# A change to a kernel

A Trainium2 kernel in raw Bass. Each change is traced through the code before it is run; then its result is given, and at the end why.

## The inputs

From the reference program:

~~~python
D_MODEL = 1024
BATCH = 1
SEQ = 256
DEPTH = 2
N_A_LAYERS = DEPTH // 2
N_B_LAYERS = DEPTH - N_A_LAYERS
A_HEADS = 8
A_DK = 128
A_DV = 128
A_KEY_W = A_HEADS * A_DK
A_VAL_W = A_HEADS * A_DV
A_CONV_CH = 2 * A_KEY_W + A_VAL_W
A_IN_W = A_CONV_CH + A_VAL_W + 2 * A_HEADS
CONV_W = 4
CHUNK = 64
B_HEADS = 8
B_DH = 128
B_W = B_HEADS * B_DH
MOBA_BLOCK = 256
MOBA_TOPK = 3
Q_SUB = 32
N_BUCKETS = 32
MAX_DIST = 2048
EPS = 1e-6
N_MIXERS = 2
RET_HEADS = 4
RET_QK_DIM = D_MODEL // RET_HEADS
RET_V_DIM = 2 * D_MODEL // RET_HEADS
RET_QK_WIDTH = RET_HEADS * RET_QK_DIM
RET_WIDTH = RET_HEADS * RET_V_DIM
ROPE_BASE = 10000.0
ATT_HEADS = 16
ATT_HEAD_DIM = 2 * D_MODEL // ATT_HEADS
ATT_WIDTH = ATT_HEADS * ATT_HEAD_DIM
LEFT_CHUNKS = 8
BAND = (LEFT_CHUNKS + 1) * CHUNK
MAX_REL = 2 * CHUNK
N_RET_LAYERS = (DEPTH + 1) // 2
N_ATT_LAYERS = DEPTH // 2
_drawn_inputs = setup_inputs
def setup_inputs(seed=0):
    out = dict(first_inputs(seed))
    for name, value in second_inputs(seed + 1).items():
        if name != "x":
            out[name + "_2"] = value
    return out
def setup_inputs(seed=0):
    import zlib
    import numpy as np
    out = dict(_drawn_inputs(seed))
    spreads = {}
    factors = {'a_norm_g': 4.999,
     'a_out_norm_g': 8.0,
     'kv_norm_g': 8.0,
     'b_norm_g': 8.0,
     'rel_bias': 2.736,
     'final_norm_g': 4.723,
     'att_q_g_2': 7.877,
     'att_k_g_2': 7.725}
    for name, (base, spread) in spreads.items():
        noise = np.random.default_rng([zlib.crc32(name.encode()), seed]).standard_normal(out[name].shape)
        drawn = base * np.exp(spread * noise) if base else spread * noise
        out[name] = jnp.asarray(drawn.astype(out[name].dtype))
    for name, factor in factors.items():
        out[name] = (out[name] * factor).astype(out[name].dtype)
    return out
~~~

## The kernel

This version passes the check below. Parts that the changes do not touch are left out, as marked.

~~~python
import numpy as np
import concourse.bass as bass
from concourse import mybir
from contextlib import ExitStack
P = 128
S = 256
D = 1024
KT = D // P
HEADS = 8
DH = 128
EPS = 1e-6
F32 = mybir.dt.float32
# ... lines 13 to 19 left out
COLS = {}
# ... lines 21 to 24 left out
    COLS[_name] = _at
    _at += _n
N_COLS = _at
C_IDENT, C_CAUSAL, C_STRICT, C_ONEHOT, N_CONST = 0, 128, 256, 384, 640
LEVELS = 7
N_CHUNKS = 112
RAW = 3
UNITS = 4
# ... lines 33 to 42 left out
def two_blocks(nc, x_in, wts, ada_w, cols_in, const_in, lmask_in, w_ab, rel_b, rel_d, dtab, pos, out,
               scr_b, scr_d):
    ctx = ExitStack()
    with ctx:
        def sb(name, shape, dt=F32):
            return ctx.enter_context(nc.sbuf_tensor(name, shape, dt))
        def sem(name):
            return ctx.enter_context(nc.semaphore(name))
        raw = sb("raw", [P, RAW, KT, 256])
        whi = sb("whi", [P, UNITS, 4, 256], F32R)
        wlo = sb("wlo", [P, UNITS, 4, 256], F32R)
        hhi = sb("hhi", [P, KT, S], F32R)
        hlo = sb("hlo", [P, KT, S], F32R)
# ... lines 56 to 59 left out
        cols = sb("columns", [P, N_COLS])
        cst = sb("cst", [P, N_CONST])
        ones = sb("ones", [P, P])
        epsc = sb("epsc", [P, 2])
# ... lines 64 to 67 left out
        ident = cst[:, C_IDENT:C_IDENT + P]
        causal = cst[:, C_CAUSAL:C_CAUSAL + P]
        strict = cst[:, C_STRICT:C_STRICT + P]
# ... lines 71 to 81 left out
        qh, kh, zt = A(0, 8, S), A(2048, 8, S), A(4096, 8, S)
        vb = A(6144, 16, P)
        kdec, kbe = A(8192, 8, P), A(9216, 8, P)
        qkd = A(10240, 16, P)
        nt = A(12288, 16, P)
        tt = A(14336, 16, P)
        uu = A(16384, 16, P)
        hf_a, xsq_a = A(10240, 8, S), A(12288, 8, S)
        pre = A(14336, 6, 259)
        sq_a, rs_a = A(16384, 4, S), A(13312, 4, S)
        vsil = A(17920, 2, S)
        raw_a = A(12288, 4, S)
        st1, vn0, vn1, wt_ = A(12288, 8, P), A(13312, 8, P), A(14336, 8, P), A(2048, 8, P)
        osq, ors, oof = A(15360, 4, S), A(3072, 4, S), A(8192, 2, S)
        pp = ring[:, 0:1, :, :].rearrange("p a b c -> p (a b c)")[:, 0:1024].rearrange("p (a b) -> p a b", a=4)
        ee = ring[:, 1:2, :, :].rearrange("p a b c -> p (a b c)")[:, 0:512].rearrange("p (a b) -> p a b", a=4)
        ke = ring[:, 1:2, :, :].rearrange("p a b c -> p (a b c)")[:, 512:1024].rearrange("p (a b) -> p a b", a=4)
        r16 = sb("r16", [16, 2, S])
        rt16 = A(9216, 4, S, parts=16)
# ... lines 101 to 103 left out
        hc = sb("hc", [P, 5, 16])
# ... lines 105 to 122 left out
        sq4 = A(2048, 4, S)
        zs_c = A(6144, 8, S)
        fb = sb("fb", [16, 512])
        rcol = sb("rcol", [16, 1])
        ps = [ctx.enter_context(nc.psum_tensor(f"ps{i}", [P, 512], F32)) for i in range(8)]
        pj = [ps[0], ps[1]]
# ... lines 129 to 134 stand in the diff
        ab_in_sem = sem("ab_in")
        rel_in_sem = sem("rel_in")
        rel_d_in_sem = sem("rel_d_in")
        lmask_in_sem = sem("lmask_in")
        pos_in_sem = sem("pos_in")
        dtab_in_sem = sem("dtab_in")
        ones_ok_sem = sem("ones_ok")
        w_units_sem = sem("w_units")
        hi_ok_sem = sem("hi_ok")
        lo_ok_sem = sem("lo_ok")
        sq_ok_sem = sem("sq_ok")
        ss_ok_sem = sem("ss_ok")
        ss_read_sem = sem("ss_read")
# ... lines 148 to 151 left out
        dve_own_sem = sem("dve_own")
        ab_ok_sem = sem("ab_ok")
        rows_ok_sem = sem("rows_ok")
        scan_ok_sem = sem("scan_ok")
        rowsT_ok_sem = sem("rowsT_ok")
        bcol_ok_sem = sem("bcol_ok")
        conv_ok_sem = sem("conv_ok")
        qk_raw_sem = sem("qk_raw")
        qk_sq_sem = sem("qk_sq")
        qk_ok_sem = sem("qk_ok")
        vsil_ok_sem = sem("vsil_ok")
        vT_ok_sem = sem("vT_ok")
# ... lines 164 to 168 left out
        nt_ok_sem = sem("nt_ok")
        kT_ok_sem = sem("kT_ok")
        kcol_ok_sem = sem("kcol_ok")
# ... lines 172 to 187 left out
        egb_sem = sem("egb")
# ... lines 189 to 196 left out
        mask_ok_sem = sem("mask_ok")
# ... lines 198 to 205 left out
        pT_ok_sem = sem("pT_ok")
        pT_v_sem = sem("pT_v")
        fin_rope_sem = sem("fin_rope")
        rope_ok_sem = sem("rope_ok")
        sd_ok_sem = sem("sd_ok")
        out_ok_sem = sem("out_ok")
# ... lines 212 to 217 stand in the diff
        bank_free = [sem(f"bank_free{i}") for i in range(2)]
        block = ctx.enter_context(nc.Block())
        @block.sync
        def _(sp):
            sp.dma_start(x[:, 0:4, :], x_in[:, 0:4, :]).then_inc(x_in_sem, 16)
            sp.dma_start(x[:, 4:8, :], x_in[:, 4:8, :]).then_inc(x_in_sem, 16)
            sp.dma_start(cols[:, :], cols_in).then_inc(cols_in_sem, 16)
            for c in range(N_CHUNKS):
                if c >= RAW:
                    sp.wait_ge(lo_ok_sem, max(2 * (c - RAW) + 2, 0))
                sp.dma_start(raw[:, c % RAW, :, :].rearrange("p a b -> p (a b)"), wts[c]).then_inc(raw_in[c % RAW], 16)
                if c == 0:
                    sp.dma_start(cst[:, :], const_in).then_inc(const_in_sem, 16)
# ... lines 231 to 244 left out
            for b in range(2):
                sp.wait_ge(bank_free[b], N_JOBS // 2)
# ... lines 247 to 249 left out
        def _(pool):
            pool.memset(ones[:, :], 1.0).then_inc(ones_ok_sem, 1)
            pool.memset(epsc[:, 0:1], EPS).then_inc(ones_ok_sem, 1)
            pool.memset(epsc[:, 1:2], 1.0).then_inc(ones_ok_sem, 1)
            pool.memset(pre[:, :, 0:3], 0.0).then_inc(ones_ok_sem, 1)
            pool.memset(fb[0:8, 256:512], NEG).then_inc(ones_ok_sem, 1)
            pool.memset(rt16[:, 3, :], 1.0).then_inc(ones_ok_sem, 1)
            pool.wait_ge(lmask_in_sem, 16)
# ... lines 258 to 263 stand in the diff
                pool.tensor_tensor(b, b, sil[:, :].unsqueeze(2).to_broadcast([P, KT, P]), ALU.mult).then_inc(ada_step_sem, 1)
                pool.wait_ge(ada_step_sem, 3 * u + 1)
                pool.tensor_tensor(b[:, 0:4, :], b[:, 0:4, :], b[:, 4:8, :], ALU.add).then_inc(ada_step_sem, 1)
                pool.wait_ge(ada_step_sem, 3 * u + 2)
                pool.tensor_tensor(b[:, 0:2, :], b[:, 0:2, :], b[:, 2:4, :], ALU.add).then_inc(ada_step_sem, 1)
                pool.wait_ge(ada_step_sem, 3 * u + 3)
                if u >= 6:
                    pool.wait_ge(ada_used_sem, u - 5)
                pool.tensor_tensor(ada_sum[:, u % 6, :], b[:, 0, :], b[:, 1, :], ALU.add).then_inc(ada_mul_sem, 1)
            pool.wait_ge(bias_sb_sem, 1)
            pool.dma_start(scr_b.rearrange("p h t -> h p t"), fb[0:8, :].unsqueeze(1).to_broadcast([8, P, 512])).then_inc(scr_out_sem, 16)
# ... lines 275 to 285 left out
            pool.tensor_scalar(fb[:, 0:127], fb[:, 127:254], 0.0, fb[:, 127:128], ALU.mult, ALU.add).then_inc(boot_sem, 1)
            pool.tensor_scalar(fb[:, 384:512], fb[:, 255:383], 0.0, fb[:, 383:384], ALU.mult, ALU.add).then_inc(boot_sem, 1)
            pool.wait_ge(boot_sem, 2)
            pool.dma_start(scr_d.rearrange("p h t -> h p t"), fb[:, :].unsqueeze(1).to_broadcast([16, P, 512])).then_inc(scr_out_sem, 16)
# ... lines 290 to 294 left out
            for h0 in range(0, 16, 8):
                pool.dma_start(bias_d[:, h0:h0 + 8, 0:256], bass.AP(scr_d.tensor, 127 + 512 * h0, [[16 * 512 - 1, P], [512, 8], [1, 256]])).then_inc(bias_ok_sem, 16)
                pool.dma_start(bias_d[:, h0:h0 + 8, 256:384], bass.AP(scr_d.tensor, 255 + 512 * h0, [[16 * 512 - 1, P], [512, 8], [1, 128]])).then_inc(bias_ok_sem, 16)
# ... lines 298 to 301 left out
        def _(pe):
            own_ss = [0]
            def mm(o, l, r, start, stop, skip=True):
                return pe.matmul(o, l, r, start=start, stop=stop, skip_group_check=skip)
            def job(J, form, hi, lo, ready=None):
                bank = v2(pj[J % 2])
                pe.wait_ge(bank_free[J % 2], J // 2)
                cs = chunks_of(J)
                for n, c in enumerate(cs):
                    for half in range(2):
                        unit = 2 * c + half
                        pe.wait_ge(lo_ok_sem, unit + 1)
                        for kk in range(4):
                            k = 4 * half + kk
                            kx = 8 * n + k
                            if ready is not None and k % 2 == 0 and n == 0:
                                pe.wait_ge(h_ok_sem, ready + k // 2 + 1)
                            for t in range(2):
                                w = slice(t * P, t * P + P)
                                for a, (ws, hs) in enumerate(((whi, hi), (whi, lo), (wlo, hi))):
                                    first = n == 0 and k == 0 and t == 0 and a == 0
                                    last = n == len(cs) - 1 and k == KT - 1 and a == 2
                                    if form == "T":
                                        m = mm(bank[:, t, :], ws[:, unit % UNITS, kk, w], hs[:, kx, :], first, last)
                                    else:
                                        m = mm(bank[:, t, :], hs[:, kx, w], ws[:, unit % UNITS, kk, :], first, last)
                        m.then_inc(w_units_sem, 1)
            def sums(src, n, width, cnt_sem, cnt):
                pe.wait_ge(ss_read_sem, own_ss[0])
                for t in range(n):
                    if cnt_sem is not None:
                        pe.wait_ge(cnt_sem, cnt(t))
                    m = mm(ssb[:, 0:width], ones[:, :], src(t), t == 0, t == n - 1)
                m.then_inc(ss_ok_sem, 1)
                own_ss[0] += 1
            def ada(n):
                pe.wait_ge(mod_ok_sem, n)
                for u in range(6 * n, 6 * n + 6):
                    pe.wait_ge(ada_mul_sem, u + 1)
                    mm(ps[7][:, u % 6:u % 6 + 1], ada_sum[:, u % 6, :], ones[:, 0:1], True, True).then_inc(ada_used_sem, 1)
            pe.wait_ge(ones_ok_sem, 6)
            sums(lambda t: xsq_a[:, t, :], 8, S, sq_ok_sem, lambda t: t // 2 + 1)
            pe.wait_ge(const_in_sem, 16)
            def turn_values(i):
                pe.wait_ge(vsil_ok_sem, i + 1)
                pe.wait_ge(vb_ok_sem, i)
# ... lines 348 to 358 stand in the diff
                        m = mm(ps[3][0:16, 0:S], A(6144, 8, 16)[:, k, :], hf_a[:, k, :], k == 0, k == KT - 1)
# ... lines 360 to 401 stand in the diff
                    b = ps[2 + g]
                    if lv:
                        pe.wait_ge(t_ok_sem, max(4 * (lv - 1) + g + 1, 0))
                    for m4 in range(4):
                        blk = 4 * g + m4
# ... lines 407 to 412 stand in the diff
                        pe.wait_ge(u_ok_sem, max(4 * (lv - 1) + g + 1, 0))
                    pe.wait_ge(pe_v_sem, 4 * lv + g + 1)
# ... lines 415 to 420 stand in the diff
                    pe.wait_ge(t_ok_sem, k + 1)
                    pe.wait_ge(u_ok_sem, max(k - 1, 0))
# ... lines 423 to 428 stand in the diff
                    h = 4 * g + n
                    m = mm(ps[2 + g][:, n * P:n * P + P], uu[:, h, :], vb[:, h, :], True, True)
                m.then_inc(un_ok_sem, 1)
            for g in range(2):
                for n in range(4):
                    h = 4 * g + n
                    m = mm(ps[4 + g][:, n * P:n * P + P], kbe[:, h, :], uu[:, 8 + h, :], True, True)
                m.then_inc(wt_ok_sem, 1)
            for g in range(2):
                pe.wait_ge(vn_ok_sem, g + 1)
                for n in range(4):
                    h = 4 * g + n
                    m = mm(ps[6 + g][:, n * P:n * P + P], kdec[:, h, :], vn0[:, h, :], True, True)
# ... lines 442 to 450 left out
            pe.wait_ge(egb_sem, 2)
            for i in range(4):
# ... lines 453 to 461 left out
                sums(lambda t: osq[:, 2 * (i % 2):2 * (i % 2) + 2, :], 1, 512, o_sq_sem, lambda t: i + 1)
# ... lines 463 to 465 left out
            def x_sums(n):
                sums(lambda t: xsq[:, t, :], 8, S, sq_ok_sem, lambda t: 4 * n + t // 2 + 1)
# ... lines 468 to 567 left out
        def _(act):
            ss_n = [0]
            def ln_exp_set():
                act.add_instruction(mybir.InstLoadActFuncSet(name=nc.get_next_instruction_name(), act_func_set_id=6, ins=[], outs=[]))
            def high(c):
                if c >= N_CHUNKS:
                    return
                for half in range(2):
                    unit = 2 * c + half
                    act.wait_ge(raw_in[c % RAW], 16 * (c // RAW + 1))
                    act.wait_ge(w_units_sem, max(unit + 1 - UNITS, 0))
                    act.wait_ge(lo_ok_sem, max(unit + 1 - UNITS, 0))
                    act.activation(whi[:, unit % UNITS, :, :], raw[:, c % RAW, 4 * half:4 * half + 4, :], ACT.Copy).then_inc(hi_ok_sem, 1)
            def at_job(J):
                for c in chunks_of(J):
                    high(c + 1)
                act.wait_ge(w_units_sem, 2 * chunks_of(J)[-1] + 2)
            def bank(J):
                return v2(pj[J % 2])
            def bank_taken(e, J):
                e.wait_ge(bank_free[J % 2], J // 2 + 1)
            def rsqrt(dst, width, scale):
                ss_n[0] += 1
                act.wait_ge(ss_ok_sem, ss_n[0])
                act.activation(dst, ssb[:, 0:width] if len(dst.shape) == 2 else v2(ssb), ACT.Ln, scale=scale, bias=epsc[:, 0:1]).then_inc(ss_read_sem, 1)
                act.wait_ge(ss_read_sem, ss_n[0])
                act.activation(dst, dst, ACT.Exp, scale=-0.5).then_inc(rs_ok_sem, 1)
            def split_h(prep, src, dst):
                for t in range(4):
                    act.wait_ge(hf_ok_sem, 8 * prep + 2 * t + 2)
                    act.activation(dst[:, 2 * t:2 * t + 2, :], src[:, 2 * t:2 * t + 2, :], ACT.Copy).then_inc(hh_ok_sem, 1)
            def square_x(J0):
                for n in range(4):
                    J = J0 + n
                    for c in chunks_of(J):
                        high(c + 1)
# ... lines 604 to 607 left out
                act.activation(xsq_a[:, 2 * t:2 * t + 2, :], x[:, 2 * t:2 * t + 2, :], ACT.Square).then_inc(sq_ok_sem, 1)
            ln_exp_set()
            act.wait_ge(ones_ok_sem, 6)
            rsqrt(rs_a[:, 0, :], S, 1.0 / D)
            high(0)
            split_h(0, hf_a, hhi)
# ... lines 614 to 660 stand in the diff
                    act.activation(pp[:, g, :], ps[2 + g][:, 0:256], ACT.Copy).then_inc(pe_v_sem, 1)
# ... lines 662 to 667 stand in the diff
            for g in range(2):
                act.wait_ge(wt_ok_sem, g + 1)
                act.activation(wt_[:, 4 * g:4 * g + 4, :], v2(ps[4 + g], P), ACT.Copy).then_inc(wv_sem, 1)
            for g in range(2):
                act.wait_ge(vn1_ok_sem, g + 1)
                act.activation(vn1[:, 4 * g:4 * g + 4, :], v2(ps[2 + g], P), ACT.Copy).then_inc(vn1v_sem, 1)
            for i in range(4):
                p2 = slice(2 * (i % 2), 2 * (i % 2) + 2)
                act.wait_ge(o_ok_sem, i + 1)
                act.activation(osq[:, p2, :], v2(ps[4 + i % 2]), ACT.Square).then_inc(o_sq_sem, 1)
                act.wait_ge(o_split_sem, max(i - 1, 0))
                rsqrt(ors[:, p2, :], 512, 1.0 / DH)
            square_x(JOB_OUT_A)
            def attend(J0, pairs, soft0, v0, normed):
# ... lines 682 to 689 left out
                def turned(i):
                    for hh in range(2):
                        act.wait_ge(pT_ok_sem, 2 * (soft0 + i) + hh + 1)
                        act.activation(pt[:, hh, :], ps[5][:, 0:384], ACT.Copy).then_inc(pT_v_sem, 1)
# ... lines 694 to 696 left out
                for i in range(pairs):
# ... lines 698 to 703 left out
                    for k, (raw_, to) in enumerate(((qraw, qn), (kraw, kn))):
                        if k:
                            split_c(J + 1)
                        act.wait_ge(w_units_sem, 2 * chunks_of(J + k)[-1] + 2)
                        if normed:
                            act.activation(sqb[:, 2 * k:2 * k + 2, :], bank(J + k), ACT.Square).then_inc(qk_sq_sem, 1)
# ... lines 710 to 782 left out
        def _(dve):
            steps = [0]
            def own(ins):
                steps[0] += 1
                ins.then_inc(dve_own_sem, 1)
            rs_n = [0]
            def low(c):
                if c >= N_CHUNKS:
                    return
                for half in range(2):
                    unit = 2 * c + half
                    dve.wait_ge(hi_ok_sem, unit + 1)
                    dve.tensor_tensor(wlo[:, unit % UNITS, :, :], raw[:, c % RAW, 4 * half:4 * half + 4, :],
                                      whi[:, unit % UNITS, :, :].bitcast(F32), ALU.subtract).then_inc(lo_ok_sem, 1)
            def lows(J):
                for c in chunks_of(J):
                    low(c + 1)
            def sums_done(J):
                dve.wait_ge(w_units_sem, 2 * chunks_of(J)[-1] + 2)
            def bank(J):
                return v2(pj[J % 2])
            def next_rs():
                rs_n[0] += 1
                dve.wait_ge(rs_ok_sem, rs_n[0])
            def wide(v, n):
                return v.unsqueeze(1).to_broadcast([P, n, v.shape[-1]])
            def prepare(prep, gain, shift, f, rs, hi, lo):
                def lo_part(p):
                    dve.wait_ge(hh_ok_sem, 4 * prep + p + 1)
                    r = slice(2 * p, 2 * p + 2)
                    dve.tensor_tensor(lo[:, r, :], f[:, r, :], hi[:, r, :].bitcast(F32), ALU.subtract).then_inc(h_ok_sem, 1)
                dve.wait_ge(h_ok_sem, 4 * prep)
                for t in range(KT):
                    m = dve.scalar_tensor_tensor(out=f[:, t, :], in0=x[:, t, :], scalar=gain(t), in1=rs, op0=ALU.mult, op1=ALU.mult)
                    if shift is not None:
                        own(m)
                        dve.wait_ge(dve_own_sem, steps[0])
                        m = dve.tensor_scalar(f[:, t, :], f[:, t, :], shift(t), None, ALU.add)
# ... lines 821 to 824 left out
            def split_o(src, tile, n):
                dve.wait_ge(dve_own_sem, steps[0])
                r = slice(tile, tile + n)
                own(dve.tensor_copy(ohi[:, r, :], src))
                dve.wait_ge(dve_own_sem, steps[0])
                return dve.tensor_tensor(olo[:, r, :], src, ohi[:, r, :].bitcast(F32), ALU.subtract)
            dve.wait_ge(cols_in_sem, 16)
            next_rs()
            low(0)
            prepare(0, lambda t: col("a_norm", t), None, hf_a, rs_a[:, 0, :], hhi, hlo)
            def conv(i, k, dst):
                dve.wait_ge(qk_ok_sem, 2 * i)
                for t in range(2):
                    tile = 8 * k + 2 * i + t
                    u = pre[:, 2 * k + t, :]
                    own(dve.tensor_scalar(dst[:, t, :], u[:, 3:259], col("conv", 4 * tile + 3), None, ALU.mult))
                    for j in (2, 1, 0):
                        dve.wait_ge(dve_own_sem, steps[0])
                        m = dve.scalar_tensor_tensor(out=dst[:, t, :], in0=u[:, j:j + S], scalar=col("conv", 4 * tile + j), in1=dst[:, t, :], op0=ALU.mult, op1=ALU.add)
                        if j:
                            own(m)
                    m.then_inc(conv_ok_sem, 1)
            def take_mod(i):
                dve.wait_ge(ada_used_sem, 6 * i + 6)
                a0 = COLS["ada_b"] + 6 * i
                dve.tensor_tensor(mod[:, 6 * i:6 * i + 6], ps[7][:, 0:6], cols[:, a0:a0 + 6], ALU.add).then_inc(mod_ok_sem, 1)
            def take_values(i):
                dve.wait_ge(vT_ok_sem, i + 1)
                for n in range(4):
# ... lines 854 to 869 stand in the diff
                        dve.wait_ge(ab_ok_sem, 1)
                        own(dve.tensor_scalar(rt16[:, 0, :], ps[3][0:16, 0:S], cols[0:16, COLS["rows"]:COLS["rows"] + 1], None, ALU.add))
                        dve.wait_ge(dve_own_sem, steps[0])
# ... lines 873 to 937 stand in the diff
                    dve.copy_predicated(T, lmask[:, lv, :].rearrange("p (a b) -> p a b", b=n), ps[2 + g][:, 256:512].rearrange("p (a b) -> p a b", b=n)).then_inc(t_ok_sem, 1)
            for g in range(2):
                dve.wait_ge(st_ok_sem, g + 1)
                dve.tensor_copy(st1[:, 4 * g:4 * g + 4, :], v2(ps[6 + g], P)).then_inc(stv_sem, 1)
            for i in range(4):
                p2 = slice(2 * (i % 2), 2 * (i % 2) + 2)
                next_rs()
                dve.wait_ge(o_split_sem, i)
                own(dve.scalar_tensor_tensor(out=oof[:, :, :], in0=v2(ps[4 + i % 2]), scalar=col("a_out"), in1=ors[:, p2, :], op0=ALU.mult, op1=ALU.mult))
                dve.wait_ge(dve_own_sem, steps[0])
                own(dve.tensor_tensor(oof[:, :, :], oof[:, :, :], zt[:, 2 * i:2 * i + 2, :], ALU.mult))
                split_o(oof[:, :, :], 2 * i, 2).then_inc(o_split_sem, 1)
            def add_x(J0, gate=None):
                for n in range(4):
# ... lines 952 to 954 left out
                    if gate is None:
                        dve.tensor_tensor(x[:, 2 * n:2 * n + 2, :], bank(J), x[:, 2 * n:2 * n + 2, :], ALU.add).then_inc(bank_free[J % 2], 1)
                    else:
# ... lines 958 to 960 left out
                        m.then_inc(bank_free[J % 2], 1)
            def attend(J0, pairs, soft0, bias, normed, modded):
# ... lines 963 to 973 left out
                def scale_p(i):
                    for hh in range(2):
# ... lines 976 to 978 left out
                        dve.wait_ge(dve_own_sem, steps[0])
# ... lines 980 to 1102 left out
            dve.wait_ge(dve_own_sem, steps[0])
# ... lines 1104 to 1109 left out
def shape_tables():
# ... lines 1111 to 1123 left out
    for lv in range(LEVELS):
# ... lines 1125 to 1134 left out
        dtab[:, h, 256:384] = full[P:, P:]
    inv = (1.0 / (np.float32(10000.0) ** (np.arange(0, 256, 2, dtype=np.float32) / np.float32(256)))).astype(np.float32)
    return cst, lmask.reshape(P, LEVELS * 64), dtab, inv
def laid_out(z):
    def split(w, rows0, cols0):
        return w[rows0:rows0 + D, cols0:cols0 + 256].reshape(KT, P, 256).transpose(1, 0, 2).reshape(P, KT * 256)
# ... lines 1141 to 1148 stand in the diff
        chunks.append(split(z["b_w_in"][0], 0, 256 * i))
        chunks.append(split(z["w_kv"], 0, 256 * i))
        chunks.append(split(z["b_w_in"][0], 0, 1024 + 256 * i))
        chunks.append(split(z["w_kv"], 0, 1024 + 256 * i))
    for n in range(4):
        chunks.append(split(z["b_w_out"][0], 0, 256 * n))
    w = z["ret_w_in_2"][0]
    for h in range(4):
        for c0 in (256 * h, 1024 + 256 * h, 4096 + 512 * h, 4096 + 512 * h + 256, 2048 + 512 * h, 2048 + 512 * h + 256):
            chunks.append(split(w, 0, c0))
# ... lines 1159 to 1175 left out
    rows = np.zeros((P, 2), np.float32)
    rows[0:8, 0] = z["a_dt_bias"][0]
    rows[0:8, 1] = z["a_log"][0]
    conv = z["a_conv_w"][0].reshape(4, 24, P).transpose(2, 1, 0).reshape(P, 96)
    cols = np.concatenate([down(z["a_norm_g"][0]), down(z["kv_norm_g"]), down(z["b_norm_g"][0]), down(z["final_norm_g"]),
# ... lines 1181 to 1211 left out
~~~

## The check

Each version is built for the chip and then run in the instruction-level simulator with its race detector on. The run must end, and the outputs must be finite and agree with the reference within bounds. A version can fail by a data race, a semaphore race, a deadlock, NaN or inf, wrong values, a read of memory that it has not written, or a refusal by the build. The simulator fills memory that was never written with NaN and refuses most reads of bytes that still belong to an earlier tile.

## Change 1, to the kernel above

~~~diff
--- before.py
+++ after.py
@@ -129,6 +129,8 @@
         ssb = ps[2]
         def v2(b, w=S):
             return b[:, :].rearrange("p (a b) -> p a b", b=w)
+        def group_banks(g):
+            return (ps[0], ps[1], ps[7], ps[2]) if g % 2 else (ps[3], ps[4], ps[5], ps[6])
         x_in_sem = sem("x_in")
         cols_in_sem = sem("cols_in")
         const_in_sem = sem("const_in")
@@ -212,6 +214,7 @@
         xn_ok_sem = sem("xn_ok")
         ce_sem = sem("ce")
         boot_sem = sem("boot")
+        tt_ok_sem = sem("tt_ok")
         rowsv_sem = sem("rowsv")
         raw_in = [sem(f"raw_in{i}") for i in range(RAW)]
         ada_in = [sem(f"ada_in{i}") for i in range(2)]
@@ -258,6 +261,9 @@
             for lv in range(LEVELS):
                 pool.tensor_copy(lmask[:, lv, :].rearrange("p (a b) -> p a b", a=4),
                                  mask_in[:, 64 * lv:64 * lv + 64].unsqueeze(1).to_broadcast([P, 4, 64])).then_inc(mask_ok_sem, 1)
+            pool.wait_ge(const_in_sem, 16)
+            pool.wait_ge(conv_ok_sem, 24)
+            pool.tensor_copy(tt[:, :, :], ident.unsqueeze(1).to_broadcast([P, 16, P])).then_inc(tt_ok_sem, 1)
             def ada_unit(u):
                 b = ring[:, u % 2, :, :]
                 pool.wait_ge(ada_in[u % 2], 16 * (u // 2 + 1))
@@ -348,11 +354,21 @@
                 for n in range(4):
                     m = pe.transpose(ps[3][:, n * P:n * P + P], vsil[:, n // 2, (n % 2) * P:(n % 2) * P + P], ident)
                 m.then_inc(vT_ok_sem, 1)
+            def key_sums(i):
+                sums(lambda t: sq_a[:, 2:4, :], 1, 512, qk_sq_sem, lambda t: 2 * i + 2)
             for i in range(4):
-                job(4 * i, "T", hhi, hlo, ready=0 if i == 0 else None)
+                job(3 * i, "T", hhi, hlo, ready=0 if i == 0 else None)
+                if i:
+                    key_sums(i - 1)
+                if i == 1:
+                    pe.wait_ge(scan_ok_sem, 1)
+                    for c in range(2):
+                        for r in range(2):
+                            m = pe.transpose(ps[5][:, c * 32 + 16 * r:c * 32 + 16 * r + 16], r16[:, r, c * P:c * P + P], ident[0:16, 0:16])
+                    m.then_inc(rowsT_ok_sem, 1)
                 if i:
                     turn_values(i - 1)
-                job(4 * i + 1, "T", hhi, hlo)
+                job(3 * i + 1, "T", hhi, hlo)
                 if i == 0:
                     pe.wait_ge(ab_in_sem, 16)
                     for k in range(KT):
@@ -360,42 +376,59 @@
                     m.then_inc(ab_ok_sem, 1)
                     pe.wait_ge(rel_in_sem, 16)
                     mm(ps[4][0:8, 0:S], A(8192, 8, parts=32), onehot, True, True).then_inc(bias_ps_sem, 1)
-                job(4 * i + 2, "T", hhi, hlo)
+                job(3 * i + 2, "T", hhi, hlo)
                 sums(lambda t: sq_a[:, 0:2, :], 1, 512, qk_sq_sem, lambda t: 2 * i + 1)
-                job(4 * i + 3, "T", hhi, hlo)
-                if i == 0:
-                    pe.wait_ge(scan_ok_sem, 1)
-                    for c in range(2):
-                        for r in range(2):
-                            m = pe.transpose(ps[5][:, c * 32 + 16 * r:c * 32 + 16 * r + 16], r16[:, r, c * P:c * P + P], ident[0:16, 0:16])
-                    m.then_inc(rowsT_ok_sem, 1)
-                sums(lambda t: sq_a[:, 2:4, :], 1, 512, qk_sq_sem, lambda t: 2 * i + 2)
+            job(12, "T", hhi, hlo)
+            key_sums(3)
             turn_values(3)
+            z_step = [0]
+            def z_part():
+                s = z_step[0]
+                z_step[0] += 1
+                J, unit, kk = 13 + s // 8, 26 + s // 4, s % 4
+                if s % 8 == 0:
+                    pe.wait_ge(bank_free[J % 2], J // 2)
+                if kk == 0:
+                    pe.wait_ge(lo_ok_sem, unit + 1)
+                k = s % 8
+                for t in range(2):
+                    for a, (ws, hs) in enumerate(((whi, hhi), (whi, hlo), (wlo, hhi))):
+                        m = mm(v2(pj[J % 2])[:, t, :], ws[:, unit % UNITS, kk, t * P:t * P + P], hs[:, k, :],
+                               k == 0 and t == 0 and a == 0, k == KT - 1 and a == 2)
+                if kk == 3:
+                    m.then_inc(w_units_sem, 1)
             pe.wait_ge(qk_ok_sem, 8)
+            def keys_turned(c, b0, b1):
+                for h in range(8):
+                    m = pe.transpose((b0 if h < 4 else b1)[:, (h % 4) * P:(h % 4) * P + P], kh[:, h, c * P:c * P + P], ident)
+                m.then_inc(kT_ok_sem, 1)
+            pe.wait_ge(ss_read_sem, own_ss[0])
+            keys_turned(1, ps[2], ps[7])
             pe.wait_ge(vb_ok_sem, 4)
             groups = [(0, 0), (0, 4), (1, 0), (1, 4)]
             for g, (c, h0) in enumerate(groups):
-                pe.wait_ge(nt_ok_sem, g)
+                if g == 1:
+                    pe.wait_ge(kcol_ok_sem, 1)
+                    pe.wait_ge(bank_free[0], 7)
+                    pe.wait_ge(bank_free[1], 6)
+                if g > 1:
+                    pe.wait_ge(nt_ok_sem, max(g - 1, 0))
                 sc = slice(c * P, c * P + P)
+                gb = group_banks(g)
                 for n in range(4):
                     h = h0 + n
                     o = slice(n * P, n * P + P)
-                    mm(ps[3][:, o], ident[0:16, h:h + 1].to_broadcast([16, P]), r16[:, 0, sc], True, True)
-                    mm(ps[4][:, o], ident[0:16, 8 + h:9 + h].to_broadcast([16, P]), r16[:, 1, sc], True, True)
-                    mm(ps[5][:, o], kh[:, h, sc], kh[:, h, sc], True, True)
-                    m = mm(ps[6][:, o], kh[:, h, sc], qh[:, h, sc], True, True)
+                    mm(gb[0][:, o], ident[0:16, h:h + 1].to_broadcast([16, P]), r16[:, 0, sc], True, True)
+                    mm(gb[1][:, o], ident[0:16, 8 + h:9 + h].to_broadcast([16, P]), r16[:, 1, sc], True, True)
+                    mm(gb[2][:, o], kh[:, h, sc], kh[:, h, sc], True, True)
+                    m = mm(gb[3][:, o], kh[:, h, sc], qh[:, h, sc], True, True)
                 m.then_inc(delta_in_sem, 1)
-            for c in range(2):
-                for h0 in (0, 4):
-                    b = ps[7 if h0 else 2]
-                    pe.wait_ge(kcol_ok_sem, c)
-                    if h0 == 0:
-                        pe.wait_ge(ss_read_sem, own_ss[0])
-                    for n in range(4):
-                        m = pe.transpose(b[:, n * P:n * P + P], kh[:, h0 + n, c * P:c * P + P], ident)
-                m.then_inc(kT_ok_sem, 1)
+            pe.wait_ge(nt_ok_sem, 3)
+            keys_turned(0, ps[5], ps[6])
+            pe.wait_ge(nt_ok_sem, 4)
+            for _ in range(3):
+                z_part()
             pe.wait_ge(kcol_ok_sem, 2)
-            pe.wait_ge(nt_ok_sem, 4)
             for lv in range(LEVELS):
                 n = 1 << lv
                 for g in range(4):
@@ -407,6 +440,7 @@
                         T = tt[:, blk, :].rearrange("p (a two b) -> p a two b", two=2, b=n)[:, :, 0, :]
                         m = mm(b[:, m4 * 64:m4 * 64 + 64], nt[:, blk, :], T if lv else ident.rearrange("p (a two) -> p a two", two=2)[:, :, 0], m4 == 0, True)
                     m.then_inc(p_ok_sem, 1)
+                z_part()
                 for g in range(4):
                     b = ps[2 + g]
                     if lv:
@@ -415,6 +449,7 @@
                     for m4 in range(4):
                         m = mm(b[:, 256 + m4 * 64:256 + m4 * 64 + 64], uu[:, 4 * g + m4, :] if lv else ident, pp[:, g, m4 * 64:m4 * 64 + 64], m4 == 0, True)
                     m.then_inc(tp_ok_sem, 1)
+                z_part()
                 for g in range(4):
                     b = ps[6 + g % 2]
                     k = 4 * lv + g
@@ -423,6 +458,7 @@
                     for m4 in range(4):
                         m = pe.transpose(b[:, m4 * P:m4 * P + P], tt[:, 4 * g + m4, :], ident)
                     m.then_inc(ut_ok_sem, 1)
+                z_part()
             pe.wait_ge(u_ok_sem, 28)
             for g in range(2):
                 for n in range(4):
@@ -614,47 +650,53 @@
             act.wait_ge(cols_in_sem, 16)
             act.activation(sil[:, :], cols[:, COLS["cond"]:COLS["cond"] + KT], ACT.Silu).then_inc(sil_ok_sem, 1)
             for i in range(4):
-                for k in range(4):
-                    J = 4 * i + k
+                for k in range(3):
+                    J = 3 * i + k
                     at_job(J)
-                    if k < 3:
-                        act.wait_ge(conv_ok_sem, max(6 * (i - 1) + 2 * k + 2, 0))
-                        act.activation(pre[:, 2 * k:2 * k + 2, 3:259], bank(J), ACT.Copy).then_inc(bank_free[J % 2], 1)
-                    else:
-                        act.activation(zt[:, 2 * i:2 * i + 2, :], bank(J), ACT.Silu).then_inc(bank_free[J % 2], 1)
-                    if k in (1, 2):
+                    act.wait_ge(conv_ok_sem, max(6 * (i - 1) + 2 * k + 2, 0))
+                    act.activation(pre[:, 2 * k:2 * k + 2, 3:259], bank(J), ACT.Copy).then_inc(bank_free[J % 2], 1)
+                    if k == 0 and i:
+                        rsqrt(rs_a[:, 2:4, :], 512, 1.0)
+                    if k:
                         r = slice(2 * k - 2, 2 * k)
                         act.wait_ge(conv_ok_sem, 6 * i + 2 * k)
                         act.activation(raw_a[:, r, :], raw_a[:, r, :], ACT.Silu).then_inc(qk_raw_sem, 1)
                         act.wait_ge(qk_raw_sem, 2 * i + k)
                         act.activation(sq_a[:, r, :], raw_a[:, r, :], ACT.Square).then_inc(qk_sq_sem, 1)
-                    if k == 2 and i == 0:
-                        ln_exp_set()
-                        act.wait_ge(rows_ok_sem, 1)
-                        act.activation(rt16[:, 1, :], rt16[:, 1, :], ACT.Exp, scale=-1.0).then_inc(rowsv_sem, 1)
-                        act.activation(rcol[:, :], cols[0:16, COLS["rows"] + 1:COLS["rows"] + 2], ACT.Exp)
-                        act.wait_ge(rowsv_sem, 1)
-                        act.activation(rt16[:, 1, :], rt16[:, 1, :], ACT.Ln, bias=epsc[0:16, 1:2]).then_inc(rowsv_sem, 1)
-                        act.wait_ge(rows_ok_sem, 2)
-                        act.activation(r16[:, 1, :], r16[:, 1, :], ACT.Exp).then_inc(scan_ok_sem, 1)
-                    if k == 3:
-                        act.wait_ge(conv_ok_sem, 6 * i + 6)
-                        act.activation(vsil[:, :, :], vsil[:, :, :], ACT.Silu).then_inc(vsil_ok_sem, 1)
-                        ln_exp_set()
-                        rsqrt(rs_a[:, 0:2, :], 512, 1.0)
-                        rsqrt(rs_a[:, 2:4, :], 512, 1.0)
+                if i == 0:
+                    ln_exp_set()
+                    act.wait_ge(rows_ok_sem, 1)
+                    act.activation(rt16[:, 1, :], rt16[:, 1, :], ACT.Exp, scale=-1.0).then_inc(rowsv_sem, 1)
+                    act.activation(rcol[:, :], cols[0:16, COLS["rows"] + 1:COLS["rows"] + 2], ACT.Exp)
+                    act.wait_ge(rowsv_sem, 1)
+                    act.activation(rt16[:, 1, :], rt16[:, 1, :], ACT.Ln, bias=epsc[0:16, 1:2]).then_inc(rowsv_sem, 1)
+                    act.wait_ge(rows_ok_sem, 2)
+                    act.activation(r16[:, 1, :], r16[:, 1, :], ACT.Exp).then_inc(scan_ok_sem, 1)
+                act.wait_ge(conv_ok_sem, 6 * i + 6)
+                act.activation(vsil[:, :, :], vsil[:, :, :], ACT.Silu).then_inc(vsil_ok_sem, 1)
+                ln_exp_set()
+                rsqrt(rs_a[:, 0:2, :], 512, 1.0)
+            at_job(12)
+            rsqrt(rs_a[:, 2:4, :], 512, 1.0)
             act.wait_ge(rowsT_ok_sem, 1)
             act.wait_ge(bcol_ok_sem, 1)
             act.activation(hc[:, 2, 8:16], hc[:, 0, 8:16], ACT.Exp).then_inc(ce_sem, 1)
+            act.activation(zt[:, 0:2, :], bank(12), ACT.Silu).then_inc(bank_free[0], 1)
+            ln_exp_set()
             for g in range(4):
                 act.wait_ge(e_pre_sem, g + 1)
                 act.activation(ee[:, :, :], ee[:, :, :], ACT.Exp).then_inc(e_ok_sem, 1)
                 if g >= 2:
                     act.wait_ge(nt_ok_sem, g)
-                    act.activation(pp[:, 0:2, :], v2(ps[3]), ACT.Exp).then_inc(egb_sem, 1)
+                    act.activation(pp[:, 0:2, :], v2(group_banks(g)[0]), ACT.Exp).then_inc(egb_sem, 1)
                 if g == 1:
                     act.wait_ge(gl_ok_sem, 1)
                     act.activation(hc[:, 2, 0:8], hc[:, 3, 0:8], ACT.Exp).then_inc(ce_sem, 1)
+            high(14)
+            def gate_z(J):
+                i = J - 12
+                act.wait_ge(w_units_sem, 2 * J + 2)
+                act.activation(zt[:, 2 * i:2 * i + 2, :], bank(J), ACT.Silu).then_inc(bank_free[J % 2], 1)
             for lv in range(LEVELS):
                 for g in range(4):
                     act.wait_ge(p_ok_sem, 4 * lv + g + 1)
@@ -662,6 +704,11 @@
                 for g in range(4):
                     act.wait_ge(ut_ok_sem, 4 * lv + g + 1)
                     act.activation(uu[:, 4 * g:4 * g + 4, :], v2(ps[6 + g % 2], P), ACT.Copy).then_inc(u_ok_sem, 1)
+                if lv in (1, 4):
+                    high(15 + lv // 4)
+                    gate_z(13 + lv // 4)
+            gate_z(15)
+            ln_exp_set()
             for g in range(2):
                 act.wait_ge(un_ok_sem, g + 1)
                 act.activation(vn0[:, 4 * g:4 * g + 4, :], v2(ps[2 + g], P), ACT.Copy).then_inc(vn_ok_sem, 1)
@@ -854,16 +901,28 @@
                     h, c = 2 * i + n // 2, n % 2
                     m = dve.tensor_scalar(vb[:, 8 * c + h, :], ps[3][:, n * P:n * P + P], hc[:, 1, 8 * c + h:8 * c + h + 1], None, ALU.mult)
                 m.then_inc(vb_ok_sem, 1)
+            def l2_normalised(i, n):
+                to, sc = ((qh, DH ** -0.5), (kh, 1.0))[n]
+                next_rs()
+                dve.scalar_tensor_tensor(out=to[:, 2 * i:2 * i + 2, :], in0=raw_a[:, 2 * n:2 * n + 2, :], scalar=sc, in1=rs_a[:, 2 * n:2 * n + 2, :], op0=ALU.mult, op1=ALU.mult).then_inc(qk_ok_sem, 1)
             dve.wait_ge(ones_ok_sem, 6)
             for i in range(4):
-                for k in range(4):
-                    J = 4 * i + k
+                for k in range(3):
+                    J = 3 * i + k
                     lows(J)
-                    if k < 3:
-                        dve.wait_ge(bank_free[J % 2], J // 2 + 1)
-                        if k == 2:
-                            dve.wait_ge(vT_ok_sem, i)
-                        conv(i, k, raw_a[:, 2 * k:2 * k + 2, :] if k < 2 else vsil)
+                    dve.wait_ge(bank_free[J % 2], J // 2 + 1)
+                    if k == 2:
+                        dve.wait_ge(vT_ok_sem, i)
+                    conv(i, k, raw_a[:, 2 * k:2 * k + 2, :] if k < 2 else vsil)
+                    if k == 0 and i:
+                        l2_normalised(i - 1, 1)
+                    if k == 1 and i == 1:
+                        dve.wait_ge(rowsT_ok_sem, 1)
+                        for c in range(2):
+                            dve.tensor_copy(hc[:, 0, 8 * c:8 * c + 8], ps[5][:, 32 * c:32 * c + 8])
+                            m = dve.tensor_copy(hc[:, 1, 8 * c:8 * c + 8], ps[5][:, 32 * c + 24:32 * c + 32])
+                        m.then_inc(bcol_ok_sem, 1)
+                        dve.wait_ge(bcol_ok_sem, 1)
                     if k == 1 and i:
                         take_values(i - 1)
                     if k == 1 and i == 0:
@@ -873,65 +932,63 @@
                         dve.scalar_tensor_tensor(out=rt16[:, 1, :], in0=rt16[:, 0, :], scalar=-1.0, in1=rt16[:, 0, :], op0=ALU.mult, op1=ALU.max).then_inc(rows_ok_sem, 1)
                         dve.wait_ge(bias_ps_sem, 1)
                         dve.tensor_copy(fb[0:8, 0:S], ps[4][0:8, 0:S]).then_inc(bias_sb_sem, 1)
-                    if k == 2 and i == 0:
-                        dve.wait_ge(rowsv_sem, 2)
-                        own(dve.scalar_tensor_tensor(out=rt16[:, 2, :], in0=rt16[:, 0, :], scalar=0.0, in1=rt16[:, 1, :], op0=ALU.max, op1=ALU.add))
-                        dve.wait_ge(dve_own_sem, steps[0])
-                        dve.tensor_tensor(r16[:, 1, :], rt16[:, 0, :], rt16[:, 2, :], ALU.subtract)
-                        own(dve.tensor_scalar(rt16[:, 1, :], rt16[:, 2, :], rcol[:, 0:1], -1.0, ALU.mult, ALU.mult))
-                        dve.wait_ge(dve_own_sem, steps[0])
-                        for c in range(2):
-                            cs = slice(c * P, c * P + P)
-                            m = dve.tensor_tensor_scan(r16[:, 0, cs], rt16[:, 3, cs], rt16[:, 1, cs], 0.0, ALU.mult, ALU.add)
-                        m.then_inc(rows_ok_sem, 1)
-                    if k == 3:
-                        if i == 0:
-                            dve.wait_ge(rowsT_ok_sem, 1)
-                            for c in range(2):
-                                dve.tensor_copy(hc[:, 0, 8 * c:8 * c + 8], ps[5][:, 32 * c:32 * c + 8])
-                                m = dve.tensor_copy(hc[:, 1, 8 * c:8 * c + 8], ps[5][:, 32 * c + 24:32 * c + 32])
-                            m.then_inc(bcol_ok_sem, 1)
-                            dve.wait_ge(bcol_ok_sem, 1)
-                        for n, (to, sc) in enumerate(((qh, DH ** -0.5), (kh, 1.0))):
-                            next_rs()
-                            dve.scalar_tensor_tensor(out=to[:, 2 * i:2 * i + 2, :], in0=raw_a[:, 2 * n:2 * n + 2, :], scalar=sc, in1=rs_a[:, 2 * n:2 * n + 2, :], op0=ALU.mult, op1=ALU.mult).then_inc(qk_ok_sem, 1)
+                if i == 0:
+                    dve.wait_ge(rowsv_sem, 2)
+                    own(dve.scalar_tensor_tensor(out=rt16[:, 2, :], in0=rt16[:, 0, :], scalar=0.0, in1=rt16[:, 1, :], op0=ALU.max, op1=ALU.add))
+                    dve.wait_ge(dve_own_sem, steps[0])
+                    dve.tensor_tensor(r16[:, 1, :], rt16[:, 0, :], rt16[:, 2, :], ALU.subtract)
+                    own(dve.tensor_scalar(rt16[:, 1, :], rt16[:, 2, :], rcol[:, 0:1], -1.0, ALU.mult, ALU.mult))
+                    dve.wait_ge(dve_own_sem, steps[0])
+                    for c in range(2):
+                        cs = slice(c * P, c * P + P)
+                        m = dve.tensor_tensor_scan(r16[:, 0, cs], rt16[:, 3, cs], rt16[:, 1, cs], 0.0, ALU.mult, ALU.add)
+                    m.then_inc(rows_ok_sem, 1)
+                l2_normalised(i, 0)
+            lows(12)
+            l2_normalised(3, 1)
             take_values(3)
+            def keys_by_position(c, to, w, b0, b1):
+                dve.wait_ge(kT_ok_sem, 2 - c)
+                for h in range(8):
+                    m = dve.tensor_scalar(to[:, h, :], (b0 if h < 4 else b1)[:, (h % 4) * P:(h % 4) * P + P], w[:, h:h + 1], None, ALU.mult)
+                m.then_inc(kcol_ok_sem, 1)
+            dve.wait_ge(mask_ok_sem, LEVELS)
+            dve.wait_ge(ce_sem, 1)
+            own(dve.scalar_tensor_tensor(out=hc[:, 4, 8:16], in0=hc[:, 1, 8:16], scalar=-1.0, in1=hc[:, 2, 8:16], op0=ALU.mult, op1=ALU.mult))
+            dve.wait_ge(dve_own_sem, steps[0])
+            keys_by_position(1, kbe, hc[:, 4, 8:16], ps[2], ps[7])
             groups = [(0, 0), (0, 4), (1, 0), (1, 4)]
             for g, (c, h0) in enumerate(groups):
+                gb = group_banks(g)
                 dve.wait_ge(delta_in_sem, g + 1)
                 dve.wait_ge(nt_ok_sem, g)
                 for n in range(4):
                     h = h0 + n
-                    m = dve.scalar_tensor_tensor(out=ee[:, n, :], in0=ps[3][:, n * P:n * P + P], scalar=hc[:, 0, 8 * c + h:8 * c + h + 1], in1=causal, op0=ALU.subtract, op1=ALU.add)
+                    m = dve.scalar_tensor_tensor(out=ee[:, n, :], in0=gb[0][:, n * P:n * P + P], scalar=hc[:, 0, 8 * c + h:8 * c + h + 1], in1=causal, op0=ALU.subtract, op1=ALU.add)
                 m.then_inc(e_pre_sem, 1)
                 b4 = slice(4 * g, 4 * g + 4)
                 if c == 0:
-                    own(dve.tensor_copy(hc[:, 3, h0:h0 + 4], v2(ps[3], P)[:, :, P - 1]))
+                    own(dve.tensor_copy(hc[:, 3, h0:h0 + 4], v2(gb[0], P)[:, :, P - 1]))
                     if g == 1:
                         dve.wait_ge(dve_own_sem, steps[0])
                         dve.tensor_tensor(hc[:, 3, 0:8], hc[:, 3, 0:8], hc[:, 0, 0:8], ALU.subtract).then_inc(gl_ok_sem, 1)
-                own(dve.tensor_tensor(nt[:, b4, :], v2(ps[4], P), wide(strict, 4), ALU.mult))
+                own(dve.tensor_tensor(nt[:, b4, :], v2(gb[1], P), wide(strict, 4), ALU.mult))
                 dve.wait_ge(e_ok_sem, g + 1)
-                own(dve.tensor_tensor(ke[:, :, :], v2(ps[5], P), ee[:, :, :], ALU.mult))
-                own(dve.tensor_tensor(qkd[:, b4, :], v2(ps[6], P), ee[:, :, :], ALU.mult))
+                own(dve.tensor_tensor(ke[:, :, :], v2(gb[2], P), ee[:, :, :], ALU.mult))
+                own(dve.tensor_tensor(qkd[:, b4, :], v2(gb[3], P), ee[:, :, :], ALU.mult))
                 dve.wait_ge(dve_own_sem, steps[0])
                 if c == 1:
                     dve.wait_ge(egb_sem, max(g - 1, 0))
                     dve.tensor_tensor(qh[:, h0:h0 + 4, P:S], qh[:, h0:h0 + 4, P:S], pp[:, 0:2, :].rearrange("p a (b c) -> p (a b) c", b=2), ALU.mult)
                 dve.tensor_tensor(nt[:, b4, :], nt[:, b4, :], ke[:, :, :], ALU.mult).then_inc(nt_ok_sem, 1)
-            dve.wait_ge(mask_ok_sem, LEVELS)
             dve.wait_ge(ce_sem, 2)
-            own(dve.scalar_tensor_tensor(out=hc[:, 4, 8:16], in0=hc[:, 1, 8:16], scalar=-1.0, in1=hc[:, 2, 8:16], op0=ALU.mult, op1=ALU.mult))
-            dve.wait_ge(dve_own_sem, steps[0])
-            for c, (to, w) in enumerate(((kdec, hc[:, 2, 0:8]), (kbe, hc[:, 4, 8:16]))):
-                dve.wait_ge(kT_ok_sem, c + 1)
-                for h in range(8):
-                    m = dve.tensor_scalar(to[:, h, :], ps[2 if h < 4 else 7][:, (h % 4) * P:(h % 4) * P + P], w[:, h:h + 1], None, ALU.mult)
-                m.then_inc(kcol_ok_sem, 1)
-            own(dve.tensor_copy(tt[:, :, :], wide(ident, 16)))
-            dve.wait_ge(dve_own_sem, steps[0])
+            keys_by_position(0, kdec, hc[:, 2, 0:8], ps[5], ps[6])
+            low(14)
+            dve.wait_ge(tt_ok_sem, 1)
             for lv in range(LEVELS):
                 n = 1 << lv
+                if lv in (2, 5):
+                    low(15 + lv // 5)
                 for g in range(4):
                     dve.wait_ge(tp_ok_sem, 4 * lv + g + 1)
                     T = tt[:, 4 * g:4 * g + 4, :].rearrange("p g c -> p (g c)").rearrange("p (a two b) -> p a two b", two=2, b=n)[:, :, 0, :]
@@ -1141,8 +1198,10 @@
     chunks = []
     w = z["a_w_in"][0]
     for i in range(4):
-        for k in range(4):
+        for k in range(3):
             chunks.append(split(w, 0, 1024 * k + 256 * i))
+    for i in range(4):
+        chunks.append(split(w, 0, 3 * 1024 + 256 * i))
     for n in range(4):
         chunks.append(split(z["a_w_out"][0], 0, 256 * n))
     for i in range(4):
~~~

### Trace

1. The diff, hunk by hunk.
- `group_banks`: even g gives ps[3..6], odd g gives ps[0], ps[1], ps[7], ps[2].
- New semaphore `tt_ok_sem`.
- Pool: after `const_in_sem` 16 and `conv_ok_sem` 24, fills `tt` with `ident`.
- PE: jobs 3i, 3i+1, 3i+2, then job 12. Key sums are delayed by one trip and the row turn moves to i = 1. `z_part` covers jobs 13 to 15. `keys_turned(1)` goes to ps[2]/ps[7] and `keys_turned(0)` to ps[5]/ps[6], with new group waits.
- PE solve: three `z_part` calls per level.
- ACT: three-k loop, delayed key rsqrt, `at_job(12)`, `high(14)`, `high(15)`, `high(16)`, `gate_z`.
- DVE: `l2_normalised` split into queries and keys, `keys_by_position`, `low(14)`, `low(15)`, `low(16)`, wait on `tt_ok_sem`.
- Host: chunks reordered to q, k, v for four i, then four z chunks.

2. Pool `tt`. `tt` is A(14336..16384) and `pre` is 6*259 = 1554 columns from 14336. Is `pre` still being read? `conv_ok_sem` reaches 4*3*2 = 24 only after the last conv, so the wait covers it. DVE takes `tt_ok_sem` before its first predicated write, and PE at lv 0 reads `ident` and then `tt` after `t_ok_sem`. The copy is SBUF to SBUF, which is legal on Pool.

3. Order of sums. PE: x, q0, k0 (after job 3), q1, k1, q2, k2, q3, k3 (after job 12). ACT `rsqrt`: x, q0 at the end of i=0, k0 at i=1 k=0, and so on, with k3 after `at_job(12)`. DVE `next_rs` is called in the same order. The three sequences agree, and `sq_a[:, 2:4]` is rewritten at k=2 only after the rsqrt that needed its sum.

4. DVE first trips, with `qk_ok_sem` counted. Its printed increments are the one in each `l2_normalised` call.
- i=0: each `conv(0, k, ...)` waits `qk_ok_sem` >= 0. At the end, `l2_normalised(0, 0)` brings it to 1.
- i=1, k=0: `lows(3)`, then `dve.wait_ge(bank_free[J % 2], J // 2 + 1)` with J=3, i.e. bank_free[1] >= 2. ACT gives that with its copy of job 3.
- Then `conv(1, 0, ...)`. Its body lies outside every hunk and still begins `dve.wait_ge(qk_ok_sem, 2 * i)`, i.e. a wait for 2.

5. Can the second increment arrive from elsewhere? It belongs to `l2_normalised(0, 1)`, called by `if k == 0 and i: l2_normalised(i - 1, 1)`, which stands after the `conv(...)` call on the same DVE stream. In the old loop both increments came at k == 3 of trip i, so 2*i held on entering trip i. PE and ACT print no increment of this semaphore; PE only waits for 8. So the value stays 1 while DVE waits for 2. The VectorE queue is strict FIFO, as the Trainium skill's PSUM page states, so the later multiply cannot pass the wait.

6. What do the others do meanwhile? PE runs job 3 and `key_sums(0)`, since ACT has squared both halves. ACT's `rsqrt(rs_a[:, 2:4, :])` completes and raises `rs_ok_sem`, but DVE never reaches `next_rs`. At k=1 ACT copies job 4 only after `conv_ok_sem` >= 6*0+2*1+2 = 4, which trip 0's 6 satisfies, then stops at `conv_ok_sem` >= 6*1+2 = 8, since the count is 6. PE's row turn needs `scan_ok_sem` 1, which is met. Its `turn_values(0)` needs `vsil_ok_sem` 1, also met. Job 4 then needs unit 8, and `lows(3)` has produced it. Job 5 needs chunk 5, which DVE's `lows(4)` would supply and never does. Every chain ends at DVE.

7. Does anything fail earlier, within trip 0? Jobs 0 to 2 use chunks 0 to 2, with chunk 3 prepared during job 2. At i=0, `conv` for v waits `vT_ok_sem` >= 0. `rows_ok_sem`, `rowsv_sem` and the scan keep their waits in the same order, only moved out of the k loop. ps[3] holds the ab sums until DVE reads them under `ab_ok_sem`. `turn_values(0)` writes ps[3] after `vsil_ok_sem` 1, which ACT gives after `rows_ok_sem` 2, itself after that read. No earlier fault shows.

8. Row turn at i=1: `hc[:, 1, ...]` is produced under `rowsT_ok_sem` at k=1 before `take_values(0)`. That order would be sound if reached.

9. Group banks, had the run reached them. g=1 waits `kcol_ok_sem` 1 (ps[2], ps[7] read), bank_free[0] >= 7 (jobs 0,2,..,12) and bank_free[1] >= 6. g=2 waits `nt_ok_sem` 1 and g=3 waits 2, matching the two alternating bank sets. ACT's read of ps[0] at g=3 comes before `nt_ok_sem` 4, because DVE waits `egb_sem` 2.

10. `z_part`: 3 + 7*3 = 24 steps give J 13..15 and units 26..31. s=8 (lv 1, third) needs `lo_ok_sem` 29, from `low(14)`. s=16 (lv 4) needs bank_free[1] >= 7, from `gate_z(13)` at lv 1, and `lo_ok_sem` 31, from `low(15)` at lv 2. `high(16)` at lv 4 needs `w_units_sem` 30, met by s=15. No cycle here. The ring loads by the sync engine and the place of `mask_in` are left out.

11. Keys: `keys_by_position(1)` waits `kT_ok_sem` 1 and (0) waits 2, matching the PE order. The weights are `hc[:, 4, 8:16]` after `ce_sem` 1 and `hc[:, 2, 0:8]` after `ce_sem` 2. The host's chunk order matches jobs 0..15.

12. Weighing. The bank, weight-slot and sum orders traced hold. The fault is the unchanged guard `dve.wait_ge(qk_ok_sem, 2 * i)` at i=1, k=0, which needs an increment issued later on the same queue. It depends on no timing and is met early, before any new bank sharing. The forecast is a deadlock with DVE waiting for `qk_ok_sem` 2 at value 1.

Verdict before the run: it deadlocks (chance of passing: 3 in 100).

### Result

The version deadlocked.

~~~text
DeadlockException: Deadlock detected!
simulate(): machine quiescent with 54 timeline(s) still parked — deadlock:
  core 0 I-1161: parked on SemWait { wait: SyncWait { sync_type: semaphore, id: 112, ant_name: Some("lo_ok"), wait_mode: sem_ge_imm, wait_value: Some(11), wait_reg: None }, receive_overhead_ns: 29 }
  core 0 I-1178: parked on DeviceAcq
~~~

## Why change 1 failed

Another version passed the same check. Against the failing version:

~~~diff
--- before.py
+++ after.py
@@ -880,7 +880,7 @@
             low(0)
             prepare(0, lambda t: col("a_norm", t), None, hf_a, rs_a[:, 0, :], hhi, hlo)
             def conv(i, k, dst):
-                dve.wait_ge(qk_ok_sem, 2 * i)
+                dve.wait_ge(qk_ok_sem, max(2 * i - 1 if k == 0 else 2 * i, 0))
                 for t in range(2):
                     tile = 8 * k + 2 * i + t
                     u = pre[:, 2 * k + t, :]
~~~

`conv` opens with `dve.wait_ge(qk_ok_sem, 2 * i)`. In trip i=1, k=0, it wants 2. The change lets trip 0 issue only `l2_normalised(0, 0)`, so the count is 1. The second increment is in `l2_normalised(i - 1, 1)`, placed after that `conv` call on the same VectorE stream. VectorE stops there with `lows(3)` done: chunks 0 to 4 are lowered and `lo_ok_sem` is 10. PE completes job 4, then in job 5 needs unit 10 and waits for 11. That is the printed `lo_ok` wait with `wait_value: Some(11)`, so I-1161 is likely PE's; the message does not name the VectorE wait.

The repair asks for `2 * i - 1` at k=0, i.e. 1 in trip 1, and keeps `2 * i` for k=1 and 2. This is a cure. At k=0 `conv` overwrites only the query half of `raw_a`, whose reader is increment 2i-1. The key half is rewritten at k=1, after increment 2i has been issued and is waited for.

The rule comes from the code: a wait may not need an increment issued later on its own queue. The skill's PSUM page calls the VectorE queue strict FIFO, so a chip would hang too (not run).

The trace in hindsight. The forecast was right, by the real cause. Steps 4 and 5 decided it: `qk_ok_sem` stays at 1 against a wait for 2. Step 6 also foretold the visible symptom, job 5 starved of chunk 5, which is exactly `lo_ok` 11 against a count of 10. The result confirms step 7, that nothing stops the run within trip 0. In the failing run PE did make the row turn of step 8, but VectorE never reached its part of steps 8 to 11; the repair touches none of them and that version passes, which settles their doubts for the simulator. Step 10 left the ring loads and `mask_in` open because their lines are left out; the verdict did not rest on them.

To carry over. When a software-pipelining change delays a producing instruction into the next trip, recount every threshold on its semaphore, including those in helper functions outside the diff, and check that no wait stands ahead of its own increment on the same in-order queue.
